# A change to a kernel

A Trainium2 kernel in raw Bass. Each change is traced through the code before it is run; then its result is given, and at the end why.

## The inputs

From the reference program:

~~~python
D_MODEL = 1024
BATCH = 1
SEQ = 512
DEPTH = 2
HEAD_DIM = 64
ROPE_DIMS = HEAD_DIM // 4
ROPE_THETA = 500000.0
Q_BLOCK = 128
CONV_W = 3
CONV_WIDTH = 512
DIFF_HEADS = 4
DIFF_V_DIM = 2 * HEAD_DIM
NSA_HEADS = 8
NSA_GROUPS = 2
NSA_HPG = NSA_HEADS // NSA_GROUPS
CMP_BLOCK = 32
CMP_STRIDE = 16
SEL_BLOCK = 64
SEL_TOPK = 16
N_LOCAL_SEL = 2
WINDOW = 512
PHI_HIDDEN = 128
BRANCH_WIDTH = 512
N_BRANCHES = 3
D_FF = 2816
ALPHA = (2 * DEPTH) ** 0.25
BETA = (8 * DEPTH) ** -0.25
LN_EPS = 1e-5
NEG = -1e30
BIG = 1e30
COL_SIZES = (CONV_WIDTH, CONV_WIDTH, CONV_WIDTH,
             DIFF_HEADS * 2 * HEAD_DIM, DIFF_HEADS * 2 * HEAD_DIM, DIFF_HEADS * DIFF_V_DIM,
             NSA_HEADS * HEAD_DIM, 6 * NSA_GROUPS * HEAD_DIM, N_BRANCHES * NSA_HEADS,
             N_BRANCHES * D_MODEL)
D_IN = sum(COL_SIZES)
SPLIT_POINTS = tuple(int(c) for c in np.cumsum(COL_SIZES)[:-1])
GRID_W = 64
CTX_LEN = 256
EPS = 1e-6
NEG_2 = -1e30
FOURIER_WIDTH = D_MODEL // 2
NA_KH = 8
def setup_inputs(seed=0):
    out = dict(first_inputs(seed))
    for name, value in second_inputs(seed + 1).items():
        if name != "x":
            out[name + "_2"] = value
    return out
def setup_inputs(seed=0):
    import zlib
    import numpy as np
    out = dict(_drawn_inputs(seed))
    spreads = {}
    factors = {'diff_lambda': 6.265,
     'diff_subln': 8.0,
     'nsa_cmp_pos': 7.435,
     'ffn_conv_b': 5.475,
     'ada_b_2': 2.976,
     'norm1_g_2': 8.0,
     'norm2_g_2': 6.324,
     'ev_q_norm_2': 8.0,
     'ev_k_norm_2': 8.0,
     'ev_sink_2': 8.0,
     'od_q_norm_2': 8.0,
     'od_k_norm_2': 8.0,
     'od_rel_bias_2': 25.041}
    for name, (base, spread) in spreads.items():
        noise = np.random.default_rng([zlib.crc32(name.encode()), seed]).standard_normal(out[name].shape)
        drawn = base * np.exp(spread * noise) if base else spread * noise
        out[name] = __import__('jax').numpy.asarray(drawn.astype(out[name].dtype))
    for name, factor in factors.items():
        out[name] = (out[name] * factor).astype(out[name].dtype)
    return out
~~~

## The kernel

This version passes the check below. Parts that the changes do not touch are left out, as marked.

~~~python
import math
from contextlib import ExitStack
import numpy as np
import concourse.bass as bass
from concourse import mybir
F32 = mybir.dt.float32
F32R = mybir.dt.float32r
ALU = mybir.AluOpType
ACT = mybir.ActivationFunctionType
AX = mybir.AxisListType
P = 128
D = 1024
S = 512
# ... lines 14 to 18 left out
PW = 2048
# ... lines 20 to 26 left out
def panel_plan():
    plan = []
    def kcols(w, cols):
        a = w[:, cols]
        k = a.shape[0] // P
        return a.reshape(k, P, a.shape[1]).transpose(1, 0, 2).reshape(P, -1)
    def add(tag, width, fn):
        plan.append((tag, width, fn))
    ada = [(l, q) for l in range(DEPTH) for q in range(48)]
    def add_ada(n=1):
        for _ in range(n):
# ... lines 38 to 44 left out
        for part, c0 in (("dq", 1536), ("dk", 2048), ("dv", 2560)):
# ... lines 46 to 118 left out
    def ffn(l):
        for part, (j0, j1) in enumerate(PARTS):
            for j in range(j0, j1):
                add((("gu", j), l), 2048, lambda i, l=l, j=j: kcols(np.concatenate(
                    [i["ffn_w_gate_2"][l][:, j * P:j * P + P], i["ffn_w_up_2"][l][:, j * P:j * P + P]], axis=1),
                    np.arange(256)))
            for m in range(8 if part < 2 else 7):
                n = P if m < 6 or part < 2 else 2 * P
# ... lines 127 to 136 stand in the diff
    f = np.float32
    p = np.arange(P)
    out = {}
    out["ident"] = np.eye(P, dtype=f)
    out["tri"] = np.concatenate([np.zeros((P, 3 * P), f), np.where(p[None, :] > p[:, None], f(NEG), f(0))], axis=1).astype(f)
    inv = (f(500000.0) ** (-np.arange(0, 16, 2, dtype=f) / f(16))).astype(f)
# ... lines 143 to 158 left out
    after = np.where(p[None, :] <= p[:, None], f(0), f(NEG)).astype(f)
# ... lines 160 to 180 left out
        both = np.stack([cl * z, -sl * z], axis=0).astype(f)
        both = both.reshape(2, n // P, P, n).transpose(2, 0, 1, 3).reshape(P, -1)
# ... lines 183 to 186 left out
    p, rows = np.arange(P), np.arange(8)
# ... lines 188 to 195 left out
        c0 = np.clip(qc - 8, 0, 48)[:, None]
        near = (kc[None, :] >= c0) & (kc[None, :] < c0 + 16)
        b = rel[:, kr[None, :] - qr[:, None] + 7, np.clip(kc[None, :] - qc[:, None] + 15, 0, 30)]
        out.append(np.where(near[None], b, np.float32(NEG)))
    return np.concatenate(out, axis=2)
def offsets(pairs):
    out, at = {}, 0
# ... lines 203 to 241 left out
    def __init__(self, ap):
        self.ap = ap
        self.free = []
class Ring:
    def __init__(self, banks):
        self.banks = banks
        self.n = 0
    def next(self):
        b = self.banks[self.n % len(self.banks)]
        self.n += 1
        return b
# ... lines 253 to 257 left out
class Lane:
    def __init__(self, sem):
        self.sem = sem
        self.after = {}
    def begin(self, eng):
        self.eng, self.n, self.seen = eng, 0, {}
    def wait_ge(self, sem, value):
        if value > self.seen.get(sem.name, 0):
            self.seen[sem.name] = value
            self.eng.wait_ge(sem, value)
# ... lines 268 to 273 left out
M0 = 17800
def build(nc, wts, cst1, cst2, big, par, crow, lamb, xin, xT, ctxT, relb, out):
# ... lines 276 to 282 left out
    with ctx:
        def sem(name):
            return ctx.enter_context(nc.semaphore(name))
        def buf(name, shape, off, dt=F32):
            n = int(np.prod(shape[1:]))
            assert off + n <= 53200 and off % 8 == 0, (name, off, n)
            return nc.alloc_sbuf_tensor_at(name, shape, dt, offset=BASE + 4 * off).ap()
        ps = ctx.enter_context(nc.psum_tensor("ps", [P, 8, 512], F32))
        banks = [Bank(ps[:, b, :]) for b in range(8)]
        lanes = {e: Lane(sem("done_" + e)) for e in ("pe", "act", "dve", "pool")}
        order = []
        def add(kind, **fields):
            u = Rec(fields, kind=kind, id=len(order))
            order.append(u)
            return u
        def PE(u):
            return "pe", u.id
        def ACT_(u):
            return "act", u.id
        def DVE(u):
            return "dve", u.id
        def POOL(u):
            return "pool", u.id
        def now(*which):
            return [(e, len(order) - 1) for e in which or ("pe", "act", "dve", "pool")]
        def at(token, less=0):
            where, n = token
            if where in lanes:
                return lanes[where].sem, lanes[where].after.get(n, 0) - less
            return token
        NRAW, NLT, NHL = 2, 2, 2
        RAW = [buf(f"raw{i}", [P, PW], i * PW) for i in range(NRAW)]
        LT = [buf(f"lt{i}", [P, 1024], 2 * PW + i * 1024) for i in range(NLT)]
# ... lines 316 to 334 left out
        def Q(name):
            a, w = poff[name]
            return PR[:, a:a + w]
# ... lines 338 to 344 left out
        small, turns, light, lows = [], [], [], []
        tick = [0]
        hook = {"gen": None, "rate": 12}
        def later(queue, wait, fn):
            queue.append((tick[0] + wait, fn))
        def run_later(queue, n=1 << 20, force=False):
            while queue and n and (force or queue[0][0] <= tick[0]):
                queue.pop(0)[1]()
                n -= 1
        def bg():
            if hook["gen"] is not None:
                try:
                    next(hook["gen"])
                except StopIteration:
                    hook["gen"] = None
        def finish_bg():
            while hook["gen"] is not None:
                bg()
                tick[0] += 1
                for queue in (turns, small, light):
                    run_later(queue, 1)
            run_later(turns, force=True)
        def step():
            tick[0] += 1
            run_later(turns, 1)
            run_later(lows, 1)
            run_later(small, 4)
            run_later(light, 1)
            if tick[0] * hook["rate"] // 12 > (tick[0] - 1) * hook["rate"] // 12:
                bg()
# ... lines 375 to 380 left out
        for n, (tag, w, _) in enumerate(plan):
# ... lines 382 to 441 left out
                def done(*tok):
                    slots[1][2][slot] = list(tok)
                    pump()
# ... lines 445 to 451 left out
                def done(*tok):
                    hl_free[h] = list(tok)
                    take_up(st["got"] + 2)
            p.done = done
            return p
        def dense(out_, sh, sl, mh, ml, first, last, end, x, weights=None, free=()):
            return PE(add("dense", out=out_, sh=sh, sl=sl, mh=mh, ml=ml, first=first, last=last, end=end,
                          weights=weights, x=list(x), free=list(free)))
        def split(src, h, l, came, free=()):
            return DVE(add("split", src=src, h=h, l=l, came=list(came), free=[t for t in free if t]))
        def evac(dst, src, came, func=None, scale=1.0, bias=0.0, free=()):
            return ACT_(add("evac", dst=dst, src=src, func=func or ACT.Copy, scale=scale, bias=bias, came=list(came), free=list(free)))
        def of_part(per_k, n0):
            return per_k[n0 >= S] if isinstance(per_k, tuple) else per_k
        def fm_chunk(p, m, nk, xh, xl, ns, ring, x=(), ready_=None):
# ... lines 467 to 502 left out
        def turn_blocks(b, srcs, came):
            return PE(add("turn_blocks", b=b.ap, srcs=srcs, eye=ident, came=list(came), free=b.free + [tab]))
        stored = [None]
        def fence(*extra, stores=True):
            w = now() + ([stored[0]] if stored[0] and stores else []) + list(extra)
            add("fence", all=w)
            return w
        sq = [0]
        def stat(n=1):
            a = sq[0] if sq[0] + n <= 248 else 0
            sq[0] = a + n
            return ST[:, a:a + n]
# ... lines 515 to 520 left out
        TOK = [(0, S)]
# ... lines 522 to 529 left out
        run_later(lows, force=True)
# ... lines 531 to 534 left out
        GR, AT = Ring(banks[0:3]), Ring(banks[5:7])
        FR = Ring(banks[0:7])
# ... lines 537 to 554 left out
        def mix(l):
# ... lines 556 to 558 left out
            MG = buf(f"mg{l}", [P, 8, S], z0 + 4096)
# ... lines 560 to 592 left out
                def turn():
                    b2 = GR.next()
                    u = add("rope", b=b2.ap, tmp=tmp, t1=t1, dst=dst, came=a, free=b2.free)
                    b2.free = tmp_free[0] = [DVE(u)]
                    rt[key] = DVE(u)
                    if then:
                        then(DVE(u))
# ... lines 600 to 660 left out
            SA = banks[3:5]
# ... lines 662 to 706 left out
                def s1():
                    causal_scores(DQ[:, h, i * P:i * P + P], DK[:, h, :], i, [rt["dq"], rt["dk"]], z)
                def weigh():
                    z["w"] = DVE(add("diff_weights", p0=z["p"][0], p1=z["p"][1], r=z["r"], inv=stat(2), c1=stat(), lam=LAM[:, 5:6],
                                     lam_t=lam_t, came=z["x"]))
# ... lines 712 to 722 left out
                    def scale():
                        z["o"] = DVE(add("diff_scale", o=OB[:, i, :], rs=rs, by=1.0 - LAM_INIT[l], came=[POOL(u), ACT_(u)]))
                    later(turns, 3, scale)
                    if i == 3:
                        def turn():
                            b2 = AT.next()
                            t = turn_blocks(b2, [OB[:, k, :] for k in range(4)], [z["o"]])
                            of[0] = [t]
                            y_t["b"] = evac(YB[:, h, :], b2.ap, [t], scale=Q(("sub", l)))
                            b2.free = [y_t["b"]]
# ... lines 733 to 736 left out
                def s1():
                    z["e"], w = room(256)
                    p = z["p"] = z["e"].ap[:, 0:8 * NCMP]
                    u = add("cmp_scores", s=ps[:, 3:5, 0:4 * NCMP], p=p, p_free=w, max=stat(8), came=[rt["nq"], cc_t[0]], free=SA[0].free,
                            parts=[(SA[g].ap[:, i * NCMP:i * NCMP + NCMP], NQ[g * 64:g * 64 + 64, c, i * P:i * P + P],
                                    KCP[g * 64:g * 64 + 64, 0:NCMP]) for i in range(4) for g in range(2)])
                    SA[0].free = [DVE(u)]
                    z["x"] = ACT_(u)
                def weigh():
                    z["w"] = DVE(add("cmp_weights", p=z["p"], sum=stat(8), inv=stat(8), s=stat(8),
                                     gate=NG[:, :, 3 * c:3 * c + 13:12].rearrange("p i g -> p g i"), ng=ng_t[0], came=z["x"]))
# ... lines 748 to 767 left out
                def s1():
                    causal_scores(NQ[:, c, i * P:i * P + P], KS[:, src, :], i, [rt["nq"], rt["ks"]], z)
                def weigh():
                    a = 3 * c + 1 + src
                    z["w"] = DVE(add("gated_weights", p=z["p"], r=z["r"], inv=stat(2), s=stat(2), gate=NG[:, i, a:a + 13:12],
                                     ng=ng_t[0], came=z["x"]))
# ... lines 774 to 814 left out
                def turn():
                    b2 = GR.next()
                    u = add("gate_turn", out=[b2.ap[:, i * 24:i * 24 + 24] for i in range(4)], g=[g[:, i * P:i * P + P] for i in range(4)],
                            eye=K("ident")[0:24, 0:24], came=a, free=b2.free)
                    ng_t[0] = evac(NG[:, :, :], b2.ap[:, 0:96].rearrange("p (i n) -> p i n", i=4), [PE(u)])
                    b2.free = [ng_t[0]]
                later(turns, 6, turn)
            KC, VC = MG[:, 0, :], MG[:, 1, :]
# ... lines 823 to 920 left out
        def layer_norm(l, which, tag, act_of, a_ks, xres, pieces, xkeep, piece_done=None):
# ... lines 922 to 994 left out
            if not last2:
                pg, pb_ = get((("lng", which), l), 1), get((("lnb", which), l), 1)
                for i in range(4):
                    def gain(i=i):
                        u = add("ln_gain", x=XT[:, i, :], g=pg.v[:, 0, :], b=pb_.v[:, 0, :], g_t=pg.w, b_t=pb_.w, came=turned_t[7])
                        if i == 3:
                            pg.done(DVE(u))
                            pb_.done(DVE(u))
                            add("load", dst=xkeep.rearrange("(i p) n -> p i n", p=P), src=XT[:, :, :], sem=s_xd, free=[DVE(u)])
# ... lines 1004 to 1031 left out
        HH = buf("hh", [P, 8, 768], M0 + 14336, F32R)
        HL = buf("hl", [P, 8, 768], M0 + 20480, F32R)
        SA = buf("sa", [P, 768], M0 + 32768)
        SQ = [buf("sq0", [P, 768], M0 + 34336), buf("sq1", [P, 768], M0 + 33536)]
        TT = [buf("tt0", [P, 768], M0 + 33536), buf("tt1", [P, 768], M0 + 34336)]
        GM = buf("gm", [P, 8, 2], M0 + 34304)
        BOTH = [(0, S), (S, 768)]
# ... lines 1039 to 1064 left out
        def early_tables(free):
            add("load", dst=CT2[:, P:], src=cst2[:, P:], sem=s_ct2, free=free)
        def early_piece(k1, t):
# ... lines 1068 to 1070 left out
            if k1 == 14:
                add("load", dst=XC[:, :, :], src=ctxT.rearrange("(k p) t -> p k t", p=P), sem=s_xc, free=[t])
# ... lines 1073 to 1080 left out
        early.update(tables=early_tables, piece=early_piece, sums=early_sums)
        def second():
            nonlocal tab
            tab, bigw = (s_ct2, 16), (s_big, 16)
            add("load", dst=BT[:, :], src=big, sem=s_big, free=now("pe", "act", "dve"))
# ... lines 1086 to 1092 left out
            def norm(l, which, both, grid=False):
# ... lines 1094 to 1097 left out
                td, hs = [None, None], ([], [])
# ... lines 1099 to 1106 left out
                def rows(j, k0, k1, rb):
# ... lines 1108 to 1121 left out
                def spread(j, d):
                    a, b = n[j]
                    sa_free[j] = [PE(add("spread", out=banks[6 + j].ap[:, 0:b - a], ones=K2("ones"), d=SA[:, a:b], came=d, free=banks[6 + j].free))]
                    return sa_free[j][0]
                if rs_t[0] is None:
                    rs_t[0] = root(0, banks[6])
                d0 = diagonal(0)
                rb = spread(0, d0)
                rows(0, 0, 2, rb)
                if both:
                    if rs_t[1] is None:
                        rs_t[1] = root(1, banks[7])
# ... lines 1134 to 1139 stand in the diff
                else:
                    rows(0, 2, 8, rb)
                rs_t[:] = [None, None]
                return hs
            def residual(b, mc, j, l, which, sums=True, grid=False):
                g0 = 16 if which == 1 else 40
                gate = MOD[:, l, g0 + mc, j:j + 1]
                u = add("residual", came=b.w, part=(by_column(b.ap), gate, by_row(XX[:, mc, :])) if grid else
                        (b.ap[:, 0:(S, C)[j]], gate, (XX, XC)[j][:, mc, :]))
                b.free = [DVE(u)]
# ... lines 1150 to 1158 stand in the diff
                if both and sums and ms[-1] == 7:
                    todo.sort(key=lambda x: (x[0] // 2, x[1]))
                for m, j in todo:
                    if both and sums and (ms[m], j) == (7, 1):
                        rs_t[0] = root(0, banks[6])
                    t = part(m, j)
                p.done(t)
            def ffn2(l, ns):
                both = len(ns) == 2
                h_ks = norm(l, 2, both)
# ... lines 1169 to 1173 left out
                for part, (j0, j1) in enumerate(PARTS):
                    prev = now("pe")[0]
                    g_ks = []
                    for j in range(j0, j1):
                        p = get((("gu", j), l), 8)
                        halves = both_chunks(p, 8, HH, HL, ns, FR, h_ks, j == 0)
# ... lines 1180 to 1189 left out
                    for m in range(8 if part < 2 else 7):
                        p = get((("wd", part, m), l), j1 - j0)
                        ms = [m] if m < 6 or part < 2 else [6, 7]
                        project(p, ms, j1 - j0, GH, GL, g_ks, l, 2, both, part == 2 and l == 0)
                        if part == 2 and l == 1:
                            add("load", dst=out[ms[0] * P:ms[-1] * P + P, :].rearrange("(k p) t -> p k t", p=P),
                                src=XX[:, ms[0]:ms[-1] + 1, :], sem=s_out, free=list(xr_t))
# ... lines 1197 to 1210 stand in the diff
                    if len(self.row) > 2:
                        self.turn(self.row.pop(0))
                def end(self):
                    self.scale(self.row[-1])
# ... lines 1215 to 1250 stand in the diff
                                    p.h[:, k, 0:width], p.l[:, k, 0:width], k == 0, k == 7, k == 7, [h_ks[0][k]],
                                    *((p.w, b.free) if k == 0 else ()))
                        step()
                for b in bs:
                    b.free_too = []
                return bs
            def attend(pairs, PB, PTB, sets, turn_banks, stages=((0, 0), (1, 1), (4, 5), (2, 3), (3, 4))):
# ... lines 1258 to 1260 left out
                def pair(n, it):
                    z = {}
                    w, nk = it["w"], it["w"] // P
                    j, jt = n % len(PB), n % len(PTB)
                    def s1():
                        b, c1 = SR2.next(), max(w, 512)
                        parts = [[(b.ap[:, g * c1 + o_:g * c1 + o_ + k[g].shape[-1]], it["q"][g], k[g]) for o_, k in it["k"]] for g in range(2)]
                        if w == 640:
                            a, e = parts
                            groups = [[a[0], e[3], a[1], e[4], *a[2:]], e[:3]]
                        else:
                            groups = [[x for two in zip(*parts) for x in two]]
                        z["r"], z["es"] = stat(2), stat(2)
                        u = add("pair_scores", p=[PB[j][:, g * w:g * w + w] for g in range(2)], s=[b.ap[:, g * c1:g * c1 + w] for g in range(2)], groups=groups,
                                plus=it["plus"](), least=it["least"], nb=stat(2), sum=z["r"], es=z["es"], sink=it["sink"],
# ... lines 1276 to 1283 left out
                    def s2():
                        z["t"] = []
                        free = ptf[jt]
                        for k0 in range(0, 2 * nk, 4):
# ... lines 1288 to 1290 left out
                            dst, src = PTB[jt][:, k0 * P:k1 * P], b.ap[:, 0:(k1 - k0) * P]
# ... lines 1292 to 1298 left out
                    def s3():
                        b, c0 = it["bank"], it["col"]
# ... lines 1301 to 1315 left out
            def score_set(members):
                b = Bank(ps[:, members[0]:members[-1] + 1, :].rearrange("p a n -> p (a n)"))
                b.free = sum((banks[a].free for a in members), [])
                return b
            nothing = lambda *_: None
            def even():
                h_ks = norm(0, 1, True)
                FT = buf("ft", [P, 4, 768], M0)
                QT = buf("eqt", [P, 4, 768], M0 + 3072)
                KT = buf("ekt", [P, 768], M0 + 6144)
                VT = buf("evt", [P, 6, P], M0 + 32000)
                NS = RS[:, 0, 0:8]
                AF = [[buf(f"af{i}", [P, 512], M0 + (34048, 34560, 19968)[i])[:, :] for i in range(3)],
                      [LT[0][:, 0:512], LT[0][:, 512:1024], LT[1][:, 0:512]]]
                OH, OL = buf("eoh", [P, 4, 768], M0 + 3072, F32R), buf("eol", [P, 4, 768], M0, F32R)
                ns_t = DVE(add("minus_sink", ns=NS, sink=Q("sink")))
                for q in range(2):
                    p = get((("ef", q), 0), 8)
                    for m, r in enumerate(both_chunks(p, 8, HH, HL, BOTH, FR, h_ks, q == 0)):
# ... lines 1335 to 1345 stand in the diff
                            v_t = evac(VT[:, i, :], b.ap[:, 128:256], [t])
                            b.free_too = [v_t]
                        def place_(b2, t2, q=q, i=i):
                            if q < 2:
                                last_t["q"] = evac(QT[:, 2 * q:2 * q + 2, i * P:i * P + P],
                                                   b2.ap[:, 0:256].rearrange("p (a n) -> p a n", a=2), [t2])
                            else:
                                last_t["q"] = evac(KT[:, i * P:i * P + P], b2.ap[:, 0:P], [t2])
                            return last_t["q"]
                        hd.push(b, t, i, 4 if q < 2 else 2, Q("evq") if q < 2 else Q("evk"), i < 4, place_, q < 2)
                def B(name):
                    a, w_ = boff[name]
# ... lines 1358 to 1370 left out
                def tokens(g):
                    y = 1 - g % 2
                    for j, (name, n, i0) in enumerate((("fl", 4, 0), ("fc", 2, 4))):
                        b, (n0, n1) = DR.next(), BOTH[j]
                        f = B(name).rearrange("p (s i n) -> p s i n", s=2, i=n)
                        for i in range(n):
                            z, c0 = (i0 + i) // 2, i % 2 * 256
# ... lines 1378 to 1388 left out
                PTB = [buf(f"ept{i}", [P, 1280], M0 + (6912, 32768)[i]) for i in range(2)]
                o_ks, pairs = ([None] * 4, [None] * 4), []
                win = K2("win")
                for c in range(4):
                    for i in range(6):
                        halves = [slice(g * 64, g * 64 + 64) for g in range(2)]
# ... lines 1395 to 1400 left out
                        def finish(b, t, c=c, n0=0 if i < 4 else 512, n=512 if i < 4 else 256):
                            o_ks[n0 > 0][c] = split(b.ap[:, 0:n], OH[:, c, n0:n0 + n], OL[:, c, n0:n0 + n], [t], [ft_read[c]])
                            assert ft_read[c]
                            return o_ks[n0 > 0][c]
                        pairs.append(dict(
                            w=w, q=[QT[pp, c, i * P:i * P + P] for pp in halves],
                            k=[(y * P, [KT[pp, j * P:j * P + P] for pp in halves]) for y, j in enumerate(blocks)],
                            plus=lambda w0=w0, w=w: [win[:, w0:w0 + w]] * 2, plus_t=[tab], scored=nothing,
                            least=[NS[:, h:h + 1] for h in (c, c + 4)], sink=[Q("sink")[:, h:h + 1] for h in (c, c + 4)],
                            came=[last_t["q"]], v=[[VT[:, j, g * 64:g * 64 + 64] for j in blocks] for g in range(2)],
                            v_t=[v_t], bank=banks[5], col=(i if i < 4 else i - 4) * P, first=i in (0, 4),
                            last=i in (3, 5), finish=finish))
# ... lines 1413 to 1424 left out
                            residual(b, 4 * q + m, j, 0, 1, False)
                    p.done(t)
                finish_bg()
                for b in banks[0:3]:
                    b.free = now("dve")
                for q in range(2):
# ... lines 1431 to 1520 stand in the diff
            ffn2(1, TOK)
        mix(0)
        ffn1(0)
        mix(1)
        ffn1(1)
        flush()
        second()
        def pe_program(T, pe):
            def matmul(*a, **kw):
                return T.matmul(*a, skip_group_check=True, **kw)
            for u in order:
# ... lines 1532 to 1584 left out
                elif kind == "diff_out":
                    for t in u.came:
                        pe.wait_ge(*at(t))
                    pe.wait_ge(*at(u.v_t))
# ... lines 1589 to 1685 left out
        def act_program(A, act):
            for u in order:
# ... lines 1688 to 1698 left out
                elif kind == "evac":
# ... lines 1700 to 1702 left out
                    if u.func == ACT.Copy and u.scale == 1.0:
                        A.activation(u.dst, u.src, ACT.Copy).then_inc(*act.inc())
                    else:
                        act.wait_ge(*prm)
                        A.activation(u.dst, u.src, u.func, scale=u.scale).then_inc(*act.inc())
# ... lines 1708 to 1796 left out
        def dve_program(V, dve):
# ... lines 1798 to 1815 left out
            for u in order:
# ... lines 1817 to 1876 left out
                elif kind == "cmp_scores":
                    dve.wait_ge(*at(PE(u)))
# ... lines 1879 to 1928 left out
                elif kind == "ln_scale":
                    dve.wait_ge(*dve.own())
                    V.bn_aggr(u.rs[:, 12:14], u.rs[:, 0:12]).then_inc(*dve.inc())
# ... lines 1932 to 1939 left out
                elif kind in ("ln_split", "ln_halves"):
                    dve.wait_ge(*at(ACT_(u)))
# ... lines 1942 to 1948 left out
                elif kind == "up_conv":
                    dve.wait_ge(*at(ACT_(u)))
                    stt(u.h[:, 1:], u.b[:, 0:S - 1], u.taps[:, 1:2], u.h[:, 1:], ALU.mult, ALU.add)
                    stt(u.h[:, 2:], u.b[:, 0:S - 2], u.taps[:, 0:1], u.h[:, 2:], ALU.mult, ALU.add)
                elif kind == "glu":
                    dve.wait_ge(*at(ACT_(u)))
# ... lines 1955 to 1986 left out
                elif kind == "head_squares":
                    dve.wait_ge(*at(ACT_(u)))
# ... lines 1989 to 2012 left out
                elif kind == "pair_scores":
                    dve.wait_ge(*at(PE(u)))
                    for t in u.plus_t + u.p_free:
                        dve.wait_ge(*at(t))
                    for g in range(2):
                        like = (lambda x: x.rearrange("p (a n) -> p a n", a=2)) if len(u.plus[g].shape) == 3 else (lambda x: x)
                        dve.wait_ge(*dve.own())
                        V.tensor_tensor_reduce(like(u.p[g]), like(u.s[g]), u.plus[g], -1.0, u.least[g], ALU.add, ALU.min,
                                               u.nb[:, g:g + 1]).then_inc(*dve.inc())
# ... lines 2022 to 2030 left out
                elif kind == "evac_dve":
# ... lines 2032 to 2035 left out
                    V.tensor_copy(u.dst, u.src).then_inc(*dve.inc())
                dve.after[u.id] = dve.n
        def pool_program(G, pool):
            def tt(o_, a, b, op):
                pool.wait_ge(*pool.own())
                G.tensor_tensor(o_, a, b, op).then_inc(*pool.inc())
            def ts(o_, a, s1, s2, op0, op1=None):
                pool.wait_ge(*pool.own())
                (G.tensor_scalar(o_, a, s1, s2, op0, op1) if op1 else G.tensor_scalar(o_, a, s1, s2, op0)).then_inc(*pool.inc())
            def inv_sqrt(o_, a):
                tt(o_, a, HALF.to_broadcast([P, a.shape[-1]]), ALU.pow)
            for u in order:
# ... lines 2048 to 2051 left out
                    G.memset(HALF, -0.5).then_inc(*pool.inc())
                    pool.wait_ge(*pool.own())
                    G.memset(ONE, 1.0).then_inc(*pool.inc())
                elif kind == "fence":
                    for t in u.all:
                        pool.wait_ge(*at(t))
# ... lines 2058 to 2063 stand in the diff
                elif kind == "diff_out":
                    pool.wait_ge(*at(ACT_(u)))
                    ts(u.rr, u.ss, 1.0 / P, 1e-5, ALU.mult, ALU.add)
                    inv_sqrt(u.rs, u.rr)
                elif kind == "ln_scale":
                    pool.wait_ge(*at(DVE(u), 1))
# ... lines 2070 to 2084 left out
        def sp_program(Y, sp):
            for u in order:
                if u.kind == "load":
                    for t in u.free:
                        sp.wait_ge(*at(t))
                    Y.dma_start(u.dst, u.src).then_inc(u.sem, 16)
# ... lines 2091 to 2099 left out
        def _(eng):
# ... lines 2101 to 2144 left out
~~~

## The check

Each version is built for the chip and then run in the instruction-level simulator with its race detector on. The run must end, and the outputs must be finite and agree with the reference within bounds. A version can fail by a data race, a semaphore race, a deadlock, NaN or inf, wrong values, a read of memory that it has not written, or a refusal by the build. The simulator fills memory that was never written with NaN and refuses most reads of bytes that still belong to an earlier tile. The race detector takes semaphore waits and drains, with what follows from them, as order. Queue order serves between TensorE's matmuls and transposes, except in the row-tile case below; on another engine it does not order a compute instruction's write after an earlier compute instruction's read, whatever the distance. It also counts as data races, when nothing orders them, two engines on one PSUM bank and 32-partition quadrant, reads included; two matmuls from different row tiles of one tiling mode into one bank and quadrant; and two Pool instructions in which different Q7 cores both read or both write the same 16 partitions, the cores being counted from each operand's start partition. A wait on an engine's compute instruction covers its earlier compute instructions. Most reads of SBUF or PSUM bytes last written under another tensor's name are refused, padding included.

## Change 1, to the kernel above

~~~diff
--- before.py
+++ after.py
@@ -127,10 +127,12 @@
                 add((("wd", part, m), l), (j1 - j0) * n, lambda i, l=l, j0=j0, j1=j1, m=m, n=n: kcols(
                     i["ffn_w_down_2"][l][j0 * P:j1 * P], np.arange(m * P, m * P + n)))
     ffn(0)
-    for q in range(12):
-        add((("oqkv", q), 1), 2048, lambda i, q=q: kcols(i["od_w_in_2"][0], np.arange(q * 256, q * 256 + 256)))
+    for g in range(4):
+        for q in (g, 4 + g, 8 + g):
+            add((("oqkv", q), 1), 2048, lambda i, q=q: kcols(i["od_w_in_2"][0], np.arange(q * 256, q * 256 + 256)))
     for q in range(4):
-        add((("oo", q), 1), 2048, lambda i, q=q: kcols(i["od_w_out_2"][0], np.arange(q * 256, q * 256 + 256)))
+        add((("oo", 0, q), 1), 6 * 256, lambda i, q=q: kcols(i["od_w_out_2"][0][:6 * P], np.arange(q * 256, q * 256 + 256)))
+    add((("oo", 1, 0), 1), 2048, lambda i: kcols(i["od_w_out_2"][0][6 * P:], np.arange(D)))
     ffn(1)
     return plan
 def const_tables():
@@ -1134,6 +1136,13 @@
                     rows(0, 2, 5, rb)
                     d1 = diagonal(1)
                     rows(0, 5, 8, rb)
+                    if grid:
+                        rc = []
+                        def ctx_row(k):
+                            if k == 0:
+                                rc.append(spread(1, d1))
+                            rows(1, k, k + 1, rc[0])
+                        return hs, ctx_row
                     def ctx_rows():
                         rows(1, 0, 8, spread(1, d1))
                     later(turns, 10, ctx_rows)
@@ -1150,9 +1159,9 @@
                 xr_t[:] = [DVE(u)]
                 if sums:
                     square(mc, j, DVE(u))
-            def project(p, ms, nk, xh, xl, per_k, l, which, both, sums, grid=False):
+            def project(p, ms, nk, xh, xl, per_k, l, which, both, sums, grid=False, ring=FR):
                 def part(m, j):
-                    (b,), t = fm_chunk(p, m, nk, xh, xl, [BOTH[j]], FR, [], per_k)
+                    (b,), t = fm_chunk(p, m, nk, xh, xl, [BOTH[j]], ring, [], per_k)
                     residual(b, ms[m], j, l, which, sums, grid)
                     return t
                 todo = [(m, j) for m in range(len(ms)) for j in range(1 + both)]
@@ -1197,14 +1206,21 @@
             U = [buf(f"u{i}", [P, 256], M0 + 33536 + 256 * i) for i in range(3)]
             UQ = [buf(f"uq{i}", [P, 256], M0 + 34336 + 256 * i) for i in range(2)]
             class Heads:
-                def __init__(self):
+                def __init__(self, ring, lags=None, u=U, uq=UQ):
+                    self.ring, self.lags, self.U, self.UQ = ring, lags, u, uq
                     self.n = 0
                     self.row = []
-                    self.u_free, self.q_free = [[], [], []], [[], []]
-                def push(self, b, t, tile, nh, g_row, rope, place_, query):
+                    self.u_free, self.q_free = [[] for _ in u], [[] for _ in uq]
+                def push(self, b, t, tile, nh, g_row, rope, place_, query, soon=False):
                     x = Rec(b=b, t=t, tile=tile, nh=nh, g=g_row, rope=rope, place=place_, n=self.n, query=query)
                     self.n += 1
                     self.squares(x)
+                    if self.lags:
+                        if soon:
+                            return x
+                        later(turns, self.lags[0], lambda: self.scale(x))
+                        later(turns, self.lags[1], lambda: self.turn(x))
+                        return
                     self.row.append(x)
                     if len(self.row) > 1:
                         self.scale(self.row[-2])
@@ -1215,36 +1231,37 @@
                     while self.row:
                         self.turn(self.row.pop(0))
                 def squares(self, x):
-                    nh, w_, j = x.nh, x.nh * 64, x.n % 2
+                    nh, w_, j = x.nh, x.nh * 64, x.n % len(self.UQ)
                     x["rs"] = stat(nh)
-                    x["rt"] = POOL(add("head_squares", b=x.b.ap[:, 0:w_], q=UQ[j][:, 0:w_], nh=nh, ss=stat(nh), rr=stat(nh), rs=x.rs,
+                    x["rt"] = POOL(add("head_squares", b=x.b.ap[:, 0:w_], q=self.UQ[j][:, 0:w_], nh=nh, ss=stat(nh), rr=stat(nh), rs=x.rs,
                                        by=1.0 if x.query else 1.0 / 64, eps=64e-6 if x.query else 1e-6, came=x.t, free=self.q_free[j]))
                 def scale(self, x):
                     b, nh, w_, tile = x.b, x.nh, x.nh * 64, x.tile
-                    u = add("head_scale", u=U[x.n % 3][:, 0:w_], q=UQ[x.n % 2][:, 0:w_], b=b.ap[:, 0:w_], nh=nh,
+                    u = add("head_scale", u=self.U[x.n % len(self.U)][:, 0:w_], q=self.UQ[x.n % len(self.UQ)][:, 0:w_], b=b.ap[:, 0:w_], nh=nh,
                             rs=x.rs.rearrange("p (h o) -> p h o", o=1).to_broadcast([P, nh, 64]), came=x.rt,
-                            free=self.u_free[x.n % 3], rope=x.rope, g=None if x.g is None else x.g.rearrange(
+                            free=self.u_free[x.n % len(self.U)], rope=x.rope, g=None if x.g is None else x.g.rearrange(
                                 "p (o n) -> p o n", o=1).to_broadcast([P, nh, 64]),
                             cos=K2("r2")[:, tile * 64:tile * 64 + 32] if x.rope else None,
                             sin=K2("r2")[:, tile * 64 + 32:tile * 64 + 64] if x.rope else None, tab=tab)
                     b.free = b.free_too + [DVE(u)]
-                    self.q_free[x.n % 2] = [DVE(u)]
+                    self.q_free[x.n % len(self.UQ)] = [DVE(u)]
                     x["d"] = DVE(u)
                 def turn(self, x):
-                    u, b2 = U[x.n % 3], FR.next()
+                    u, b2 = self.U[x.n % len(self.U)], self.ring.next()
                     t = turn_blocks(b2, [u[:, y * P:y * P + P] for y in range(x.nh // 2)], [x.d])
-                    self.u_free[x.n % 3] = [t]
+                    self.u_free[x.n % len(self.U)] = [t]
                     b2.free = [x.place(b2, t)]
-            def tm_bank(p, i, h_ks, width=256):
-                b = FR.next()
-                b.free_too = []
+            def tm_bank(p, i, h_ks, ring, width=256):
+                b = ring.next()
+                b.free_too, free, b.free = [], b.free, None
                 for k in range(8):
                     t = dense(b.ap[:, 0:width], HH[:, k, i * P:i * P + P], HL[:, k, i * P:i * P + P],
                               p.h[:, k, 0:width], p.l[:, k, 0:width], k == 0, k == 7, k == 7, [h_ks[i >= 4][k]],
-                              *((p.w, b.free) if k == 0 else ()))
+                              *((p.w, free) if k == 0 else ()))
+                    step()
                 return b, t
-            def tm_first(p, h_ks, width=256):
-                bs = [FR.next() for _ in range(4)]
+            def tm_first(p, h_ks, ring, width=256):
+                bs = [ring.next() for _ in range(4)]
                 for k in range(8):
                     for i, b in enumerate(bs):
                         b.w = dense(b.ap[:, 0:width], HH[:, k, i * P:i * P + P], HL[:, k, i * P:i * P + P],
@@ -1335,11 +1352,11 @@
                         for b, (n0, n1) in zip(r, BOTH):
                             f_t = evac(FT[:, 2 * q + m, n0:n1], b.ap[:, 0:n1 - n0], [b.w])
                             b.free = [f_t]
-                hd, last_t = Heads(), {}
+                hd, last_t = Heads(FR), {}
                 for q in range(3):
                     p = get((("eqkv", q), 0), 8)
                     for i in range(6):
-                        b, t = tm_bank(p, i, h_ks)
+                        b, t = tm_bank(p, i, h_ks, FR)
                         if i == 5:
                             p.done(t)
                         if q == 2:
@@ -1431,90 +1448,164 @@
                     p = get((("eo", 1, q), 0), 4)
                     project(p, range(4 * q, 4 * q + 4), 4, OH, OL, o_ks, 0, 1, True, True)
             def odd():
-                h_ks = norm(1, 1, True, True)
+                h_ks, ctx_row = norm(1, 1, True, True)
+                at_norm = now()
                 QT = buf("oqt", [P, 8, S], M0)
-                KT = buf("okt", [P, 8, 768], M0 + 26624)
-                VX = buf("ovx", [P, 4, D], M0 + 4096)
-                VC = buf("ovc", [P, 2, D], M0 + 12288)
-                hd, last_t = Heads(), {}
-                for q in range(12):
-                    p = get((("oqkv", q), 1), 8)
-                    n = 4 if q < 4 else 6
-                    firsts = tm_first(p, h_ks) if q == 0 else []
-                    run_later(turns, force=True)
-                    for i in range(n):
-                        b, t = (firsts[i], firsts[i].w) if firsts else tm_bank(p, i, h_ks)
-                        if i == n - 1:
-                            p.done(t)
-                        if q >= 8:
-                            if hd.row:
-                                hd.end()
-                            dst = (VX[:, i, :] if i < 4 else VC[:, i - 4, :])[:, (q - 8) * 256:(q - 8) * 256 + 256]
-                            v_t = evac(dst, b.ap[:, 0:256], [t])
-                            b.free = [v_t]
-                            continue
-                        def place_(b2, t2, i=i, q=q):
-                            src = b2.ap[:, 0:256].rearrange("p (a n) -> p a n", a=2)
-                            if q >= 4:
-                                at_ = [(KT, 2 * q - 8, i * P, 0, P, Q("odk"))]
-                            elif i == 0:
-                                at_ = [(QT, 2 * q, 448, 0, 64, Q("odq")), (QT, 2 * q, 0, 64, P, Q("odq"))]
-                            else:
-                                at_ = [(QT, 2 * q, i * P - 64, 0, P, Q("odq"))]
-                            for T_, c0, n0, a0, a1, gain in at_:
-                                last_t["q"] = evac(T_[:, c0:c0 + 2, n0:n0 + a1 - a0], src[:, :, a0:a1], [t2], scale=gain)
-                            return last_t["q"]
-                        hd.push(b, t, i, 4, None, False, place_, q < 4)
-                w = fence()
-                OH = buf("oh", [P, 8, S], M0, F32R)
+                KT = [buf(f"okt{i}", [P, 2, 768], M0 + 26624 + 1536 * i) for i in range(2)]
+                VX = [buf(f"ovx{i}", [P, 4, 256], M0 + 4096 + 1024 * i) for i in range(2)]
+                VC = [buf(f"ovc{i}", [P, 2, 256], M0 + 6144 + 512 * i) for i in range(2)]
+                OH = buf("oh", [P, 8, S], M0 + 14336, F32R)
                 OL = buf("ol", [P, 8, S], M0 + 18432, F32R)
-                E = buf("oe", [P, 13, 256], M0 + 14336)
-                PB = [buf(f"opb{i}", [P, 1024], M0 + 22528 + 1024 * i) for i in range(4)]
-                PTB = [buf(f"opt{i}", [P, 1024], M0 + 32768 + 1024 * i) for i in range(2)]
+                E = buf("oe", [P, 13, 256], M0 + 29696)
+                PB = [buf(f"opb{i}", [P, 1024], M0 + 12288 + 1024 * i) for i in range(2)] + [LT[0][:, :]]
+                PTB = [[buf(f"opt{i}{g}", [P, 512], M0 + w) for g, w in enumerate(ws)] for i, ws in enumerate(((7168, 7680), (33024, 34848)))]
+                ring, SB, OB, TR = Ring([banks[1], banks[2], banks[0]]), banks[4:6], banks[7], Ring([banks[6], banks[3]])
                 s_e = [sem(f"s_e{i}") for i in range(4)]
-                e_free = [w] * 4
-                zero_t = POOL(add("zeros", bufs=(E[:, 12, :],)))
+                e_free, zero_t = [at_norm] * 4, [None]
                 def load_bias(h):
                     e_ = E[:, 3 * (h % 4):3 * (h % 4) + 3, :].rearrange("p v n -> p (v n)")
                     add("load", dst=e_, src=relb[h], sem=s_e[h % 4], free=e_free[h % 4])
-                for h in range(4):
-                    load_bias(h)
-                o_ks, pairs = [None] * 8, []
-                for c in range(8):
+                pb_free, pt_free = [[], [], []], [[], []]
+                q_t, k_t, v_t, group_out = [None] * 4, [None] * 4, [None] * 4, [None] * 4
+                groups, o_ks, plain = [0], [None] * 8, [None] * 8
+                def pair(n):
+                    g4, c, i, j, jt = n // 8, n // 4, n % 4, n % 3, n % 2
+                    y, x = g4 % 2, c % 2
+                    halves = [slice(g * 64, g * 64 + 64) for g in range(2)]
+                    kt = KT[y][:, x, :]
+                    near = [(0, kt[:, i * P:i * P + 256])] if i < 3 else [(0, kt[:, 384:512]), (P, kt[:, 0:P])]
+                    keys = near + [(256, kt[:, 512:768])]
+                    z = {}
+                    def s1():
+                        v = [3 * ((2 * c + g) % 4) + (0, 1, 1, 2)[i] for g in range(2)]
+                        z["r"] = stat(2)
+                        u = add("pair_scores", p=[PB[j][:, g * 512:g * 512 + 512] for g in range(2)], s=[b.ap for b in SB],
+                                groups=[[(b.ap[:, o_:o_ + k.shape[-1]], QT[pp, c, i * P:i * P + P], k[pp, :])
+                                         for o_, k in keys for b, pp in zip(SB, halves)]],
+                                plus=[E[:, a::12 - a, :] for a in v], least=[3e38] * 2, nb=stat(2), sum=z["r"], es=None, sink=None,
+                                came=[q_t[g4], k_t[g4]], plus_t=[zero_t[0]] + [(s_e[h % 4], 16 * (h // 4 + 1)) for h in (2 * c, 2 * c + 1)],
+                                free=SB[0].free + SB[1].free, p_free=pb_free[j])
+                        for b in SB:
+                            b.free = [DVE(u)]
+                        z["a"] = ACT_(u)
+                        if i == 3:
+                            for h in (2 * c + 4, 2 * c + 5):
+                                if h < 16:
+                                    e_free[h % 4] = [DVE(u)]
+                                    load_bias(h)
+                    def weigh():
+                        z["e"] = DVE(add("pair_weights", r=z["r"], es=None, zz=None, inv=stat(2),
+                                         p=[PB[j][:, g * 512:g * 512 + 512] for g in range(2)], came=z["a"]))
+                        z["t"] = []
+                    def turn(g):
+                        b = TR.next()
+                        t = turn_blocks(b, [PB[j][:, k * P:k * P + P] for k in range(4 * g, 4 * g + 4)], [z["e"]])
+                        b.free = [evac(PTB[jt][g], b.ap, [t], free=pt_free[jt])]
+                        z["t"] += b.free
+                        pb_free[j] = [t]
+                    def out_():
+                        o4 = OB.ap[:, i * P:i * P + P]
+                        u = add("pair_out", out=[o4[pp, :] for pp in halves], p=PTB[jt], n=4, came=z["t"] + [v_t[g4]],
+                                v=[[V_[:, k, h * 64:h * 64 + 64] for V_, k in ((VX[y], i), (VX[y], (i + 1) % 4), (VC[y], 0), (VC[y], 1))]
+                                   for h in (2 * x, 2 * x + 1)], free=OB.free if i == 0 else [])
+                        pt_free[jt] = [PE(u)]
+                        if i == 3:
+                            if c < 6:
+                                plain[c] = evac(QT[:, c, :], OB.ap, [PE(u)])
+                                OB.free = [plain[c]]
+                            else:
+                                o_ks[c] = split(OB.ap, OH[:, c, :], OL[:, c, :], [PE(u)])
+                                OB.free = [o_ks[c]]
+                            if x:
+                                group_out[g4] = PE(u)
+                    return weigh, s1, out_, lambda: turn(0), lambda: turn(1)
+                def heads_part():
+                    fly, n = [None] * 4, 0
+                    while n < 32 or any(fly):
+                        new = n < 32 and n // 8 < groups[0]
+                        fly = [pair(n) if new else None] + fly[:3]
+                        n += new
+                        if not any(fly):
+                            yield
+                        for stage, age in ((0, 1), (1, 0), (2, 3), (3, 2), (4, 2)):
+                            if fly[age]:
+                                fly[age][stage]()
+                                yield
+                hd = Heads(TR, (8, 14), U + [LT[1][:, 0:256]], UQ + [LT[1][:, 256:512]])
+                def old(g):
+                    while g >= 2 and group_out[g - 2] is None:
+                        bg()
+                    return [group_out[g - 2]] if g >= 2 else []
+                def place_q(g, i):
+                    at_ = [(448, 0, 64), (0, 64, P)] if i == 0 else [(i * P - 64, 0, P)]
+                    def place_(b2, t2):
+                        src = b2.ap[:, 0:256].rearrange("p (a n) -> p a n", a=2)
+                        for n0, a0, a1 in at_:
+                            q_t[g] = evac(QT[:, 2 * g:2 * g + 2, n0:n0 + a1 - a0], src[:, :, a0:a1], [t2], scale=Q("odq"))
+                        return q_t[g]
+                    return place_
+                def place_k(g, i):
+                    def place_(b2, t2):
+                        src = b2.ap[:, 0:256].rearrange("p (a n) -> p a n", a=2)
+                        k_t[g] = evac(KT[g % 2][:, :, i * P:i * P + P], src, [t2], scale=Q("odk"), free=old(g))
+                        return k_t[g]
+                    return place_
+                hook["gen"], hook["rate"] = heads_part(), 4.6
+                early_heads = []
+                for g in range(4):
+                    p = get((("oqkv", g), 1), 8)
+                    firsts = tm_first(p, h_ks, Ring(SB + [banks[0], banks[3]])) if g == 0 else []
                     for i in range(4):
-                        halves = [slice(g * 64, g * 64 + 64) for g in range(2)]
-                        near = [(0, KT[:, c, i * P:i * P + 256])] if i < 3 else [(0, KT[:, c, 384:512]), (P, KT[:, c, 0:P])]
-                        keys = [(o_, [k[pp, :] for pp in halves]) for o_, k in near + [(256, KT[:, c, 512:768])]]
-                        def plus(c=c, i=i):
-                            v = [3 * ((2 * c + g) % 4) + (0, 1, 1, 2)[i] for g in range(2)]
-                            return [E[:, a::12 - a, :] for a in v]
-                        def scored(t, c=c, i=i):
-                            if i == 3:
-                                for h in (2 * c + 4, 2 * c + 5):
-                                    if h < 16:
-                                        e_free[h % 4] = [t]
-                                        load_bias(h)
-                        def finish(b, t, c=c):
-                            o_ks[c] = split(b.ap, OH[:, c, :], OL[:, c, :], [t])
-                            return o_ks[c]
-                        pairs.append(dict(
-                            w=512, q=[QT[pp, c, i * P:i * P + P] for pp in halves], k=keys, plus=plus,
-                            plus_t=[zero_t] + [(s_e[h % 4], 16 * (h // 4 + 1)) for h in (2 * c, 2 * c + 1)], scored=scored, least=[3e38] * 2, sink=None, came=[last_t["q"]],
-                            v=[[V_[:, j, h * 64:h * 64 + 64] for V_, j in ((VX, i), (VX, (i + 1) % 4), (VC, 0), (VC, 1))]
-                               for h in (2 * c, 2 * c + 1)],
-                            v_t=[v_t], bank=banks[6 + c % 2], col=i * P, first=i == 0, last=i == 3, finish=finish))
-                for _ in attend(pairs, PB, PTB, [score_set((0, 1)), score_set((2, 3))], banks[4:6]):
-                    pass
-                for b in banks[0:4]:
+                        b, t = (firsts[i], firsts[i].w) if firsts else tm_bank(p, i, h_ks, ring)
+                        if i == 3:
+                            p.done(t)
+                        x = hd.push(b, t, i, 4, None, False, place_q(g, i), True, g == 0)
+                        if g == 0:
+                            early_heads.append(x)
+                            if i:
+                                hd.scale(early_heads[i - 1])
+                    if g == 0:
+                        hd.scale(x)
+                        for y in range(8):
+                            later(light, 4 + 3 * y, lambda y=y: ctx_row(y))
+                        for y, x in enumerate(early_heads):
+                            later(turns, 8 + 2 * y, lambda x=x: hd.turn(x))
+                        zero_t[0] = POOL(add("zeros", bufs=(E[:, 12, :],), came=now("pe", "act", "dve")))
+                        for h in range(4):
+                            load_bias(h)
+                    p = get((("oqkv", 4 + g), 1), 8)
+                    for i in range(6):
+                        b, t = tm_bank(p, i, h_ks, ring)
+                        if i == 5:
+                            p.done(t)
+                        hd.push(b, t, i, 4, None, False, place_k(g, i), False)
+                    p = get((("oqkv", 8 + g), 1), 8)
+                    for i in range(6):
+                        b, t = tm_bank(p, i, h_ks, ring)
+                        dst = (VX[g % 2][:, i, :] if i < 4 else VC[g % 2][:, i - 4, :])
+                        v_t[g] = evac(dst, b.ap[:, 0:256], [t], free=old(g))
+                        b.free = [v_t[g]]
+                    p.done(t)
+                    groups[0] = g + 1
+                for c in range(6):
+                    while plain[c] is None:
+                        bg()
+                    o_ks[c] = split(QT[:, c, :], OH[:, c, :], OL[:, c, :], [plain[c]], [t])
+                hook["rate"] = 15
+                run_later(turns, force=True)
+                ring = Ring(banks[0:3])
+                for q in range(4):
+                    p = get((("oo", 0, q), 1), 6)
+                    if q:
+                        project(p, [2 * q, 2 * q + 1], 6, OH, OL, o_ks, 1, 1, False, False, True, ring)
+                        continue
+                    for m, (b,) in enumerate(both_chunks(p, 6, OH, OL, TOK, ring, o_ks, True)):
+                        residual(b, m, 0, 1, 1, False, True)
+                finish_bg()
+                for b in SB:
                     b.free = now("dve")
-                fence()
-                for q in range(4):
-                    p = get((("oo", q), 1), 8)
-                    if q:
-                        project(p, [2 * q, 2 * q + 1], 8, OH, OL, o_ks, 1, 1, False, True, True)
-                        continue
-                    for m, (b,) in enumerate(both_chunks(p, 8, OH, OL, TOK, FR, o_ks, True)):
-                        residual(b, m, 0, 1, 1, grid=True)
+                p = get((("oo", 1, 0), 1), 2)
+                project(p, range(8), 2, OH[:, 6:8, :], OL[:, 6:8, :], o_ks[6:], 1, 1, False, True, True, FR)
             even()
             ffn2(0, BOTH)
             odd()
@@ -2058,6 +2149,8 @@
                     pool.wait_ge(*pool.own())
                     G.memset(ST[:, 252:253], 0.0).then_inc(*pool.inc())
                 elif kind == "zeros":
+                    for t in u.came:
+                        pool.wait_ge(*at(t))
                     for z in u.bufs:
                         pool.wait_ge(*pool.own())
                         G.memset(z[tuple([slice(None)] * len(z.shape))], 0.0).then_inc(*pool.inc())
~~~

### Trace

1. Hunks in order.
   - `panel_plan`: the oqkv panels come as q = g, 4+g, 8+g. `oo` becomes four panels of 6·256 = 1536 columns and one of 2·1024 = 2048.
   - `norm`: with `grid` it returns `ctx_row` in place of a queued `ctx_rows`.
   - `project`: takes a `ring`.
   - `Heads`: takes ring, lags and buffer lists; `push` can return early.
   - `tm_bank`: sets `b.free` to None and steps once per k. `tm_first` takes a ring.
   - `even`: passes `FR`.
   - `odd`: rewritten. It has new KT, VX, VC, OH, E, PB and PTB placements and banks 1,2,0 / 4,5 / 7 / 6,3; QT, OL and the semaphores s_e0..3 stay. Pairs run from a background generator.
   - Pool `zeros`: waits on `u.came`.

2. Panels. The consumer asks for `("oqkv", g)`, `4+g`, `8+g`, then `("oo", 0, q)` with 6 and `("oo", 1, 0)` with 2. That is the plan's order. Rows 6P to 1023 give k = 2, matching `OH[:, 6:8, :]` and `o_ks[6:]`. This closes.

3. Space, in words after M0.
   - QT 0–4096, VX 4096–6144, VC 6144–7168, PTB[0] 7168–8192, PB[0:2] 12288–14336.
   - OH 14336–18432 and OL 18432–22528, over HH and HL.
   - KT 26624–29696, E 29696–33024, PTB[1] 33024–33536 and 34848–35360, U 33536–34304, UQ 34336–34848.
   - The top is 17800 + 35360 = 53160 words, 212640 bytes, against the assert's 53200 words, 212800 bytes. It fits, and offsets are multiples of 8.

4. Does E or PTB[1] overwrite live SA? SA is 32768–33536. E[:, 12] is 32768–33024, the x part. `zeros` has `came=now("pe", "act", "dve")`, taken after norm and tm_first, and Pool now waits on it. The context diagonal is `SA[:, 512:768]` = 33280–33536, inside PTB[1][0]. PE reads it in `spread` at `ctx_row(0)`. PTB[1] is written by ACT after a later PE transpose, so that wait covers `spread`. This closes.

5. Queue timing for group 0. tm_first uses banks 4, 5, 0, 3. Scales 0..3 are added at once. `ctx_row` y is queued at 4+3y (4..25) and the head turns at 8, 10, 12, 14. K tile i takes 8 steps. K tile 4 starts after 32 steps, past 25, so `h_ks[1]` has eight entries. K head 4 is pushed at tick 8, scaled at 16 and turned at 22. `turns` stays sorted as 8, 10, 12, 14, 16, 22, 24. Could a bank be reused with `free` None? Ring 1, 2, 0 returns after 24 steps; the scale lands after 8. This closes.

6. Heads buffers. U index n % 4: turn(0) at tick 8 precedes scale(4) at 16. UQ index n % 3: squares(3) follows scale(0), and later squares(n+3) comes 24 steps after squares(n), past its scale. Head to head, this closes.

7. Do U and UQ meet norm's buffers? `TT = [tt0 at M0 + 33536, tt1 at M0 + 34336]`, each 768 wide. U[0], U[1], U[2] are 33536, 33792, 34048, which is exactly tt0. UQ[0] and UQ[1] are the first 512 words of tt1. Previously `run_later(turns, force=True)` stood between tm_first and the first push, so all context rows were queued before a head wrote U. That force is gone for q = 0. Now scales 0..2 write U[0..2] on DVE, then context rows come at ticks 4, 7, 10, and the PE turns reading U[2] only at tick 12. If `rows(1, ...)` stages in TT, then `tt0[:, 512:768]` = 34048–34304 is U[2], and `tt0[:, 0:256]` is U[0]. Either way a row would write a live head buffer. `rows(1, k, k + 1, rc[0])` passes no head token, and scale 2 has `free=self.u_free[2]`, which is empty. No printed wait ties the two.

8. Is TT really the row staging? The body of `rows` (lines 1108–1121) is left out. `td, hs = [None, None], ([], [])` gives two temporary tokens, matching two TT buffers, and TT is 768 wide, enough for both parts. SQ belongs to the squares by its name. The printed lines strongly suggest it and do not settle it.

9. Pair pipeline. At iteration n: weigh of n-1, s1 of n, out of n-3, turns of n-2. PB slot n % 3 is freed by the turns of n-3, one iteration earlier. PTB slot n % 2 is freed by out of n-2, which comes an iteration before the turns of n. First trips and n = 31 behave alike, and `any(fly)` drains the tail. This closes.

10. Overwrites by group. K and V of g = 2 go to slot 0 with `free=old(g)`, whose `PE(u)` is the last pair_out of group 0. It also covers score reads on PE. `plain[c]` overwrites QT[:, c] after pair_out, after its scores. Splits into OH for c < 6 carry `[t]`, the last dense. c = 6, 7 wait on a PE instruction after every dense. This closes.

11. Semaphores and banks. Bias h waits for 16·(h // 4 + 1) on s_e[h % 4]. Load h+4 is issued only after the DVE of pair i = 3 has read h, whose DVE wait covered the previous 16. One load per semaphore is in flight. Bank 7: spread and the context rows finish before the first pair_out, subject to the hidden tokens; afterwards `OB.free` carries the evac. SB hands banks 4 and 5 over from scales 0 and 1. The two halves score into different banks, so row tiles do not meet. The Trainium skill counts a conflict by bank and quadrant, and none shows here.

12. Output. `ring = Ring(banks[0:3])` avoids 4–7 and 3 while pairs drain. `finish_bg()` precedes `o_ks[6:]`. Squares are taken only in the last panel, over all eight rows. This closes.

13. Weighing. Memory, rings, pair slots and bias counts close. What stays open is the overlap of `TT` and `U` while the context rows run after the early scales. The old order kept those apart and nothing printed replaces it. It would show as an unordered write against a PE read or a DVE write, before any value check. If `rows` stages elsewhere, the version should pass, with PTB[1][0] over SA as the riskiest closed access. The forecast leans to the race.

Verdict before the run: it fails with a data race (chance of passing: 47 in 100).

### Result

The version failed with a data race.

~~~text
RaceCondition: Single-core race (core 0)
READ(u2_155) without proper synchronization with prior op WRITE(tt0_78) which is DVE instruction #3194, but this READ is only synchronized with DVE instructions through #3192.
Prior Instruction I-32099 : DVE TensorScalarPtr wait:S[done_dve]>=2569 out=[dt.float32@tt0_78_set+512:[[768, 128], [1, 256]]] in=[dt.float32@xc_68_set+512:[[2048, 128], [1, 256]], dt.float32@gm_80_set+5:[[16, 128], [1, 1]], dt.float32@ps_set+3584:[[4096, 128], [1, 256]]] op0=AluOpType.mult reverse0=False op1=AluOpType.mult reverse1=False apply_transpose=False is_tensor_scalar_addr=False is_scalar_tensor_tensor=True is_tensor_tensor_scan=False negate_second_output=False  update:S[done_dve]++1
Current Instruction I-15985 :  PE Matmult wait:S[done_act]>=1455 out=[dt.float32@ps_set+3072:[[4096, 128], [1, 128]]] in=[dt.float32@ct1_57_set:[[1916, 128], [1, 128]], dt.float32@u2_155_set:[[256, 128], [1, 128]]] start_tensor_calc=True stop_tensor_calc=True is_transpose=True tile_size=(128, 128) tile_position=(0, 0) 
~~~

## Trying a fix

Step 7 found this fault. The write is context row 2: `gm_80` +5 is row 2's second column, and `tt0_78` +512 is M0 + 34048. The read is head 2's turn of `u2_155`, the same bytes. DVE #3194 follows the covered #3192. Head 2 needs storage outside TT; the other head buffers miss both context halves.

~~~diff
--- before.py
+++ after.py
@@ -1532,5 +1532,5 @@
                                 fly[age][stage]()
                                 yield
-                hd = Heads(TR, (8, 14), U + [LT[1][:, 0:256]], UQ + [LT[1][:, 256:512]])
+                hd = Heads(TR, (8, 14), U[:2] + [LT[1][:, 512:768], LT[1][:, 0:256]], UQ + [LT[1][:, 256:512]])
                 def old(g):
                     while g >= 2 and group_out[g - 2] is None:
~~~

The ring keeps four U buffers, so its reuse counts stay. U[0] and U[1] lie in the x half of `tt0`, UQ in the x half of `tt1`, and LT lies below M0, so late context rows meet no live head. No space is added. The risk is a left-out use of `LT[1][:, 512:768]`, though `PB` already takes all of `LT[0]`. A second fault in the long rewrite could also appear, in bank handovers or bias loads. Passing is more likely than not. Chance of passing: 71 in 100.

The patched version failed with a data race.

~~~text
RaceCondition: Single-core race (core 0)
WRITE(sa_75) without proper synchronization with prior op WRITE(sa_75) which is Pool instruction #267, but this WRITE is only synchronized with Pool instructions through #262.
Prior Instruction I-33995 :  PL TensorTensor wait:S[done_pool]>=261 out=[dt.float32@sa_75_set:[[768, 128], [1, 512]]] in=[dt.float32@sa_75_set:[[768, 128], [1, 512]], dt.float32@sq1_77_set:[[768, 128], [1, 512]]] op=AluOpType.add  update:S[done_pool]++1
Current Instruction I-32869 : DVE TensorTensor wait:S[done_dve]>=2854 out=[dt.float32@sa_75_set:[[768, 128], [1, 512]]] in=[dt.float32@ct1_57_set:[[1916, 128], [0, 4], [1, 128]], dt.float32@st_61_set+240:[[256, 128], [1, 4], [0, 128]]] op=AluOpType.mult  update:S[done_dve]++1
~~~

### A second try, on top of the first

The first race is gone, and a second fault that it hid shows. Pool #267, itself waiting for `done_pool` 261, adds `sq1_77` into `sa_75`. The DVE write, waiting for `done_dve` 2854, is ordered only after Pool #262. Its 512 columns and scale at `st_61` +240 likely make it `diagonal(0)` of `norm(1, 2, False)`. There `root(0, banks[6])` runs only if `rs_t[0] is None`; it alone would bring order after the new squares. The change's `return hs, ctx_row` leaves `norm` before `rs_t[:] = [None, None]`, and the odd projection, with `both` false, sets no new root. So the old token stays, and the diagonal gets no new scale. A repair can clear `rs_t` on that exit too. Both roots and `diagonal(1)` are queued by then, so clearing there loses nothing.

~~~diff
--- before.py
+++ after.py
@@ -1143,4 +1143,5 @@
                                 rc.append(spread(1, d1))
                             rows(1, k, k + 1, rc[0])
+                        rs_t[:] = [None, None]
                         return hs, ctx_row
                     def ctx_rows():
~~~

`norm(1, 2, False)` now adds its own `root` after the eight rows of squares, so the diagonal follows the Pool sums and uses the new scale. The late context rows use `rc[0]`, spread from the saved `d1`, as the old queued rows did after the same reset. No space or bank is added, and bank 6 carries the token of its last evacuation. The message came at the end of `odd`, so the pairs passed the detector; remaining risk is in the last feed-forward and the values. Chance of passing: 86 in 100.

The patched version passed the check.

The pass shows the two patches suffice together; the first failed alone, the second was not run alone, and nothing was run on a chip. The bodies of `root` and `diagonal` are left out: that the second write is `diagonal(0)` with an old root is inferred from the operands and the printed calls, and the pass bears it out. That `LT[1][:, 512:768]` has no other live use also rests on left-out lines and on the pass. They cure both faults: head 2 leaves `tt0`, and `norm(1, 2, False)` makes a new root. No overlap and no part of the change is given up. "The message came at the end of `odd`" is false: by the try's own cause the write is in the `norm` of `ffn2(1, TOK)`, after `odd`.

## Why change 1 failed

The deciding rule, from the first message, is that a cross-engine read needs a wait that covers the last write to its bytes. In the earlier kernel a step inside `tm_first` issued all context rows before any head wrote `U`; the change queues them on `light` after the early scales.

A wait alone would not serve: by the code's order context row 2 comes between the scale of query tile 2 and its turn. A chip can be harmed, since PE can then read the row's values in place of the queries.

The second fault has its own rule, from the code: a cached root must be cleared or replaced before the next `norm` uses it, because `norm` makes one only where it finds None and the last odd projection sets none. Before the change every path reached `rs_t[:] = [None, None]`. A wait would not cure this one either, because no new scale would be made.

The trace in hindsight. Step 7 decided the first fault, naming `tt0[:, 512:768]` = 34048–34304 against `U[2]` and the lost flush. Of its two cases the message shows the first, at offset 512. Step 8 rested on the left-out body of `rows`; the message settles that context rows write `tt0`. Step 13, "If `rows` stages elsewhere, the version should pass", is false: the stale `rs_t` remains, as the second run showed. Step 12 closed the output without following the next `norm`, and step 1 saw the early return without the reset that it skips.

To carry over. When a forced flush is removed or a function gains an early return, list the scratch buffers that deferred work still writes against the new live buffers by address, and every state reset that the return skips.
